# A change to a kernel

A Trainium2 kernel in Tile for eight cores. Each change is traced through the code before it is run; then its result is given, and at the end why.

## The inputs

From the reference program:

~~~python
D_MODEL = 1024
BATCH = 1
SEQ = 128
DEPTH = 2
DEC_BATCH = 1
DEC_SEQ = 512
PAST_LEN = 128
GRID_W = 64
CONV_W = 512
N_HEADS = 8
HEAD_DIM = 64
ATTN_W = N_HEADS * HEAD_DIM
POOL_W = 512
POOL_SIZES = (2, 4, 8, 16)
POOL_GROUP = POOL_W // len(POOL_SIZES)
N_BRANCH = 3
BRANCH_W = 512
WIN_H_MAX = 8
WIN_W = 16
Q_BLK_W = 16
K_BAND_W = Q_BLK_W + WIN_W
CTX_Q_BLOCK = 128
D_FF = 2816
CONV_K = 3
EPS = 1e-6
IN_W = 3 * CONV_W + 3 * ATTN_W + POOL_W + N_BRANCH * D_MODEL
kernel_name = "hybrid_diffusion_prefix_trunk_step"
F32 = jnp.float32
_drawn_inputs = setup_float32
def setup_float32(seed: int = 0) -> dict:
    key = jax.random.key(0)
    ks = jax.random.split(key, 24)
    nrm = jax.random.normal
    D = D_MODEL
    return {
        "x_prompt": nrm(ks[0], (BATCH, SEQ, D), F32),
        "x_sample": nrm(ks[1], (DEC_BATCH, DEC_SEQ, D), F32),
        "cache_kv": nrm(ks[2], (DEC_BATCH, DEPTH, 2, N_HEADS, PAST_LEN, HEAD_DIM), F32),
        "c": nrm(ks[3], (DEC_BATCH, D), F32),
        "c_ctx": nrm(ks[4], (D,), F32),
        "w_mod": nrm(ks[5], (DEPTH, D, 6 * D), F32) * (0.5 * D ** -0.5),
        "b_mod": nrm(ks[6], (DEPTH, 6 * D), F32) * 0.02,
        "g_norm1": 1.0 + 0.02 * nrm(ks[7], (DEPTH, D), F32),
        "g_norm2": 1.0 + 0.02 * nrm(ks[8], (DEPTH, D), F32),
        "w_in": nrm(ks[9], (DEPTH, D, IN_W), F32) * D ** -0.5,
        "conv_w": nrm(ks[10], (DEPTH, CONV_K, CONV_W), F32) * CONV_K ** -0.5,
        "rpb": nrm(ks[11], (DEPTH, N_HEADS, 2 * WIN_H_MAX - 1, 2 * WIN_W - 1), F32) * 0.1,
        "pool_w": nrm(ks[12], (DEPTH, len(POOL_SIZES), POOL_GROUP, POOL_GROUP), F32) * POOL_GROUP ** -0.5,
        "pool_scale": 1.0 + 0.02 * nrm(ks[13], (DEPTH, POOL_W), F32),
        "w_branch": nrm(ks[14], (DEPTH, N_BRANCH, BRANCH_W, D), F32) * BRANCH_W ** -0.5,
        "w_out": nrm(ks[15], (DEPTH, D, D), F32) * D ** -0.5,
        "ffn_w_up": nrm(ks[16], (DEPTH, D, 2 * D_FF), F32) * D ** -0.5,
        "ffn_conv": nrm(ks[17], (DEPTH, CONV_K, D_FF), F32) * CONV_K ** -0.5,
        "ffn_w_down": nrm(ks[18], (DEPTH, D_FF, D), F32) * D_FF ** -0.5,
        "g_final": 1.0 + 0.02 * nrm(ks[19], (D,), F32),
    }
def setup_float32(seed=0):
    import zlib
    import numpy as np
    out = dict(_drawn_inputs(seed))
    spreads = {}
    factors = {'cache_kv': 3.418,
     'g_norm1': 2.813,
     'g_norm2': 6.731,
     'rpb': 23.856,
     'pool_scale': 8.0,
     'g_final': 8.174}
    for name, (base, spread) in spreads.items():
        noise = np.random.default_rng([zlib.crc32(name.encode()), seed]).standard_normal(out[name].shape)
        drawn = base * np.exp(spread * noise) if base else spread * noise
        out[name] = __import__('jax').numpy.asarray(drawn.astype(out[name].dtype))
    for name, factor in factors.items():
        out[name] = (out[name] * factor).astype(out[name].dtype)
    return out
def setup_inputs():
    return {k: jnp.asarray(v).astype(jnp.bfloat16) for k, v in setup_float32(0).items()}
~~~

## The kernel

This version passes the check below. Parts that the changes do not touch are left out, as marked.

~~~python
import numpy as np
import ml_dtypes
import concourse.bass as bass
from concourse import mybir
ALL = ("core_a", "core_b", "hbm")
F32 = mybir.dt.float32
BF = mybir.dt.bfloat16
ACT = mybir.ActivationFunctionType
ALU = mybir.AluOpType
AX = mybir.AxisListType
G8 = [list(range(8))]
D = 1024
# ... lines 13 to 54 left out
def kernel(tc, ins, outs):
    import contextlib
    nc = tc.nc
    V, A, T = nc.vector, nc.scalar, nc.tensor
# ... lines 59 to 62 left out
    flip_tab = nc.inline_tensor(np.ascontiguousarray(np.eye(128, dtype=np.float32)[::-1]).astype(ml_dtypes.bfloat16), name="fliptab")
    rpb_pad = nc.dram_tensor("rpb_pad", [1024], BF)
    es = contextlib.ExitStack()
    with es:
        cp = es.enter_context(tc.sbuf_pool(name="const", bufs=1))
        wp = es.enter_context(tc.sbuf_pool(name="work", bufs=2))
        w1 = es.enter_context(tc.sbuf_pool(name="work1", bufs=1))
# ... lines 70 to 73 left out
        def psum_mm():
            return pmm.tile([128, 512], F32, name="mm")
        def psum_at():
            return pat.tile([128, 512], F32, name="at")
        def mm(out, lhsT, rhs, start, stop):
            return T.matmul(out, lhsT=lhsT, rhs=rhs, start=start, stop=stop, skip_group_check=True)
        AG = "R p f -> S p R f"
# ... lines 81 to 85 left out
        def exch(items, stream):
            with tc.collective(replica_groups=G8, shared_outs=[d for d, _, _ in items], sems=len(items), stream=stream) as cc:
                for k, (d, s, pat_) in enumerate(items):
                    sz = {"sizes": {"p": 16}} if "(p g)" in pat_ else {}
                    n = cc.remote_dma_broadcast_einops(d, s, remote_sem=cc.sems[k], repeat=pat_, **sz)
                    chain(nc.cur_bb.bb.instructions[-1])
                    cc.wait_inc(cc.sems[k], n, acquire=[d])
        def reduce_scatter(dst, src, stream):
            with tc.collective(replica_groups=G8, shared_outs=[dst], shared_ins=[src], sems=1, stream=stream) as cc:
                n = cc.remote_dma_broadcast_einops(dst, src, remote_sem=cc.sems[0], reduce="R p S f -> S p f", op=ALU.add)
# ... lines 96 to 98 left out
        def load(out, in_, depth=3, after=None):
# ... lines 100 to 108 left out
        A.dma_start(out=cR[0:1, :], in_=ins["c"][:, :])
        A.dma_start(out=cR[1:2, :], in_=ins["c_ctx"].rearrange("(o d) -> o d", o=1))
        ident = cp.tile([128, 128], BF, name="ident")
        A.dma_start(out=ident[:], in_=ident_tab[:, :])
        B2 = cp.tile([96, 128], BF, name="B2")
        A.dma_start(out=B2[:], in_=ins["b_mod"].rearrange("l (j d) -> (l j) d", d=128))
        R = cp.tile([64, 128], BF, name="R")
        V.memset(R[:], 0.0)
        A.dma_start(out=R[0:8, :], in_=ins["g_norm1"][0].rearrange("(k p) -> k p", p=128))
# ... lines 118 to 120 left out
        for q in range(2):
            load_wmod(0, q, depth=4)
        S, P = Stream(), Stream()
        xn = xp.tile([128, 5, 1024], BF, name="xall", offset=0)
        for t in range(4):
            load(xn[:, t, :], ins["x_sample"][0, t * 128:(t + 1) * 128, :], depth=4)
        load(xn[:, 4, :], ins["x_prompt"][0], depth=4)
        pid = nc.sync.partition_id()
        flip = cp.tile([128, 128], BF, name="flip")
# ... lines 130 to 132 left out
        def load_small():
            nc.sync.dma_start(out=R[9:11, :], in_=ins["g_norm2"][:, :])
            nc.sync.dma_start(out=R[11:12, :], in_=ins["g_final"].rearrange("(o d) -> o d", o=1))
            fc = ins["ffn_conv"].rearrange("l t d -> (l t) d")
            for m in range(3):
                w = 128 if m < 2 else 96
                nc.sync.dma_start(out=R[12 + 6 * m:18 + 6 * m, :w], in_=fc[:, m * 128:m * 128 + w])
# ... lines 140 to 146 stand in the diff
            st.h = cp.tile([128, 8, n], BF, name="h" + nm)
            st.u = [cp.tile([128, n + 2], BF, name="u%d" % m + nm) for m in range(3)]
            for t in st.u:
                nc.gpsimd.memset(t[:, 0:1], 0.0)
                nc.gpsimd.memset(t[:, n + 1:n + 2], 0.0)
            st.hm = cp.tile([64, n + 2], BF, name="hm" + nm)
            nc.gpsimd.memset(st.hm[:, 0:1], 0.0)
            nc.gpsimd.memset(st.hm[:, n + 1:n + 2], 0.0)
        wmf = wmod[0][:].rearrange("p j d -> p (j d)")
        xgs = [{k: wmf[:, o_:o_ + 8 * w_].rearrange("p (r f) -> p r f", r=8) for k, o_, w_ in (("A", 0, 256), ("B", 2048, 256), ("P", 4096, 128))},
               {k: cp.tile([128, 8, w_], BF, name="xg" + k)[:] for k, w_ in (("A", 258), ("B", 254), ("P", 128))}]
        ones = cp.tile([128, 128], BF, name="ones")
        V.memset(ones[:], 1.0)
        win, wbr, wout, wup, wdn, wp2, wb2, ckv, wbp, E, bmt = [], [], [], [], [], [], [], [], [], [], []
        for l in range(2):
            win.append(cp.tile([128, 8, 832], BF, name="win%d" % l))
            wbr.append(cp.tile([128, 2, 4, 128], BF, name="wbr%d" % l))
            wout.append(cp.tile([128, 8, 128], BF, name="wout%d" % l))
            wup.append(cp.tile([128, 8, 2, 352], BF, name="wup%d" % l))
            wdn.append(cp.tile([128, 3, 1024], BF, name="wdn%d" % l))
            wp2.append(wp2[0] if l else w1.tile([128, 4, 128], BF, name="wp2"))
            wb2.append(wb2[0] if l else w1.tile([128, 4, 128], BF, name="wb2"))
            ckv.append(cp.tile([128, 2, 64], BF, name="ckv%d" % l))
            wbp.append(cp.tile([128, 8, 128], BF, name="wbp%d" % l))
            E.append(cp.tile([128, 8, 48], BF, name="E%d" % l))
            bmt.append([cp.tile([128, 8, 32], BF, name="bm%d%d" % (l, v)) for v in range(3)])
        def load_win(l, secs, **kw):
            wi = ins["w_in"][l].rearrange("(k p) c -> p k c", p=128)
            for s in secs:
                if s < 7:
                    off = {0: 256, 3: 320, 1: 0, 4: 64, 2: 128, 5: 192, 6: 384}[s]
                    load(win[l][:, :, off:off + 64], wi[:, :, bass.ds(pid * 64 + s * 512, 64)], **kw)
                else:
                    b = s - 7
                    load(win[l][:, :, 448 + b * 128:576 + b * 128], wi[:, :, bass.ds(pid * 128 + 3584 + b * 1024, 128)], **kw)
                kw.pop("after", None)
# ... lines 183 to 190 left out
        def load_out(l, **kw):
            load(wout[l][:], ins["w_out"][l].rearrange("(k p) c -> p k c", p=128), **kw)
# ... lines 193 to 198 left out
        def load_dn(l, **kw):
            wd = ins["ffn_w_down"][l]
            for m in range(3):
                w = 128 if m < 2 else 96
                load(wdn[l][:w, m, :], wd[m * 128:m * 128 + w, :], **kw)
# ... lines 204 to 210 stand in the diff
            base = 32 + l * 465
# ... lines 212 to 224 stand in the diff
        load(xo[:, 0:4, :], ins["x_sample"][0, :, bass.ds(pid * 128, 128)].rearrange("(t p) d -> p t d", p=128))
        load(xo[:, 4, :], ins["x_prompt"][0, :, bass.ds(pid * 128, 128)])
        load_branch(0)
        load_out(0)
        pc = psum_at()
        pcb = pc[:].bitcast(BF)
        T.transpose(pcb[:, 0:2], cR[:, :], ident[0:2, 0:2])
# ... lines 232 to 235 left out
        V.tensor_scalar(cth[:], cth[:], 1.0, 0.5, ALU.add, ALU.mult)
# ... lines 237 to 240 left out
        msum, mod, av, gtv, shb, mg8 = [], [], [], [], [], []
        for l in range(2):
            msum.append(cp.tile([128, 6, 8, 2], F32, name="msum%d" % l))
            mod.append(cp.tile([128, 6, 2], F32, name="mod%d" % l))
            av.append(cp.tile([128, 2, 2], F32, name="av%d" % l))
            gtv.append(cp.tile([128, 2], F32, name="gtv%d" % l))
            shb.append(cp.tile([128, 2, 8, 2], BF, name="shb%d" % l))
            mg8.append(mg8[0] if l else [cp.tile([128, 8, 32], F32, name="mg8a"), cp.tile([128, 8, 64], F32, name="mg8b")])
        pidv = nc.vector.partition_id()
        def mods_send(l, q):
            ps = psum_at()
            lo, hi = (0, 16) if q == 0 else (16, 48)
            for jk in range(lo, hi):
                mm(ps[:, 2 * (jk - lo):2 * (jk - lo) + 2], wmod[l][:, jk, :], cT[:], True, True)
            w = 2 * (hi - lo)
            mp = w1.tile([128, w], F32, name="mp%d" % q)
            V.tensor_copy(mp[:], ps[:, 0:w])
            exch([(mg8[l][q][:], mp[:], AG)], "M")
        def mods_recv(l, q):
            lo, hi = (0, 16) if q == 0 else (16, 48)
            ms = msum[l][:].rearrange("p j k s -> p (j k s)")[:, 2 * lo:2 * hi]
            V.tensor_reduce(ms, mg8[l][q][:].rearrange("p r c -> p c r"), axis=AX.X, op=ALU.add)
            mj = msum[l][:].rearrange("p j k s -> p (j k) s")[:, lo:hi, :]
            V.tensor_tensor(mj, mj, bT[:, 48 * l + lo:48 * l + hi].unsqueeze(2).broadcast_to([128, hi - lo, 2]), ALU.add)
        def mods_own(l):
            V.tensor_copy(mod[l][:].unsqueeze(2), msum[l][:, :, bass.ds(pidv, 1), :])
            for i in range(2):
                g = C[:, G1O:G1O + 1] if i == 0 else C[:, G2O + l:G2O + l + 1]
                if (l, i) != (0, 0):
                    V.tensor_scalar(av[l][:, i, :], mod[l][:, 1 + 3 * i, :], 1.0, g, ALU.add, ALU.mult)
                    V.tensor_copy(shb[l][:, i, :, :], msum[l][:, 3 * i, :, :])
            V.tensor_scalar(gtv[l][:], mod[l][:, 2, :], 0.5, None, ALU.mult)
        bias = [[cp.tile([128, 6, 2], F32, name="bias%d%d" % (l, i)) for i in range(2)] for l in range(2)]
# ... lines 274 to 276 left out
        def make_bias(l, i):
# ... lines 278 to 292 left out
            else:
                pv = ps[:, 0:12].rearrange("p (h t s) -> p h t s", h=2, t=3)
# ... lines 295 to 297 left out
        def make_pool_w(l):
# ... lines 299 to 335 left out
        def norm_x(st, key, lo, hi, a):
            n = hi - lo
            x = st.x[:, lo:hi]
            A.activation(sqb[key][:, :n], x, ACT.Square)
            xa = w1.tile([128, 258], BF, name="xa" + key)
            V.tensor_scalar(xa[:, :n], x, a, None, ALU.mult)
            return xa
        def norm_send(q_, key, n, xa):
            nb = (n + 127) // 128
            ps = psum_at()
            for q in range(nb):
                mm(ps[:, q:q + 1], sqb[key][:, 128 * q:128 * q + 128], ones[:, 0:1], True, True)
            row = w1.tile([128, 3], F32, name="row" + key)
            V.tensor_copy(row[:, :nb], ps[:, 0:nb])
            exch([(sss[q_][key][:, :, 0:nb], row[:, 0:nb], AG), (xgs[q_][key][:, :, :n], xa[:, :n], AG)], key)
        def norm_stats(q_, key, n):
            nb = (n + 127) // 128
            tot = wp.tile([128, 3], F32, name="ntot")
            V.tensor_reduce(tot[:, :nb], sss[q_][key][:, :, 0:nb].rearrange("p r q -> p q r"), axis=AX.X, op=ALU.add)
            y = newton_rsqrt(tot[:, :nb], nb, 1.0 / D)
            dgs = w1.tile([128, NB[key], 128], BF, name="dgs" + key)
            for q in range(nb):
                w = min(128, n - 128 * q)
                V.tensor_scalar(dgs[:, q, :w], ident[:, :w], y[:, q:q + 1], None, ALU.mult)
            return dgs
        def norm_apply(q_, st, key, lo, hi, dgs):
# ... lines 362 to 370 left out
        def gemm(ps, lhs, rhs, ks=8):
            for k in range(ks):
                r = mm(ps, lhs(k), rhs(k), k == 0, k == ks - 1)
            return r
        def sm_head(ps, ncols):
            nmx = wp.tile([128, 1], F32, name="nmx")
            V.tensor_reduce(nmx[:], ps[:, :ncols], axis=AX.X, op=ALU.max, negate=True)
            pr = wp.tile([128, 384], BF, name="pr")
            sm = wp.tile([128, 1], F32, name="smx")
            A.activation(pr[:, :ncols], ps[:, :ncols], ACT.Exp, bias=nmx[:], accum_out=sm[:])
            return pr, sm
        def sm_norm(sm):
            rc = wp.tile([128, 1], F32, name="rc")
            V.reciprocal(rc[:], sm[:])
            dg = wp.tile([128, 128], BF, name="dg")
            V.tensor_scalar(dg[:], ident[:], rc[:], None, ALU.mult)
            return dg
        def sm_tr(pr, dg, ncols):
            pp = psum_at()
            for t in range(ncols // 128):
                mm(pp[:, t * 128:(t + 1) * 128], pr[:, t * 128:(t + 1) * 128], dg[:], True, True)
            pT = wp.tile([128, 384], BF, name="pT")
            A.copy(pT[:, :ncols], pp[:, :ncols])
            return pT
        def win_sec(st, l, ps, s, lo, hi, p0=0):
            return gemm(ps[:, p0 + lo:p0 + hi], lambda k: win[l][:, k, s * 128:s * 128 + 128], lambda k: st.h[:, k, lo:hi])
        def region(st, nm, shape, off):
            return xp.tile(shape, BF, name=nm, offset=off)
        def conv_y(st, l, pbq, q0):
# ... lines 400 to 403 left out
            cv = w1.tile([64, n], BF, name="cv" + nm)
# ... lines 405 to 408 left out
        def pool_pz(st, l, ps, c0):
            for t in range(st.nt):
                for k in range(8):
                    mm(ps[:, c0 + t * 64:c0 + (t + 1) * 64], st.h[:, k, t * 128:(t + 1) * 128], win[l][:, k, 384:448], k == 0, k == 7)
        def pool_band(st, pzs):
            n = st.n
            pd = psum_mm()
            tb = 0 if st.i == 0 else 4
            for t in range(st.nt):
                lo, hi = max(0, 128 * t - 8), min(n, 128 * t + 136)
                mm(pd[0:64, lo:hi], pzs[:, t, :], btab[:, tb + t, 0:hi - lo], t == 0, t == st.nt - 1)
            pl = w1.tile([128, n // 2], BF, name="pl" + st.nm)
            for hf in range(2):
                A.copy(pl[64 * hf:64 * hf + 64, :], pd[0:64, hf * (n // 2):(hf + 1) * (n // 2)])
            return pl
        def pool_proj(st, l, plg, outs_):
            for r in range(8):
                for hf in range(2):
                    mm(outs_[hf], wbp[l][64 * hf:64 * hf + 64, r, :], plg[64 * hf:64 * hf + 64, r, :], r == 0, r == 7)
        HALF = "R (p g) f -> S (R p) g f"
        def gates(st, l, b_):
            n, i, nm = st.n, st.i, st.nm
# ... lines 431 to 458 stand in the diff
                load_dn(1)
            vb = w1.tile([128, 4, 8, 32], BF, name="vb")
            pa_ = phv[64:128, :]
            for j0 in range(2):
# ... lines 463 to 487 stand in the diff
                sc = psum_at()
                mm(sc[:, 0:256], flip[:], bmt[l][v][:].rearrange("p a b -> p (a b)"), True, False)
                ql = qT[64:128, 128 * j:128 * j + 128]
                kr = ck[64:128, :].rearrange("p (r c) -> p r c", c=64)[:, :, kb:kb + 32]
# ... lines 492 to 589 stand in the diff
            V.tensor_tensor(m1[:], t2[:], t0[:], ALU.add)
            p1 = psum_mm()
            for q in range(2):
                for a in range(4):
                    mm(p1[:].rearrange("p (r c) -> p r c", r=8)[:, :, 32 * q:32 * q + 32], wbr[l][:, 1, a, :],
                       S.atg[q][:, a, :].rearrange("p (r c) -> p r c", r=8), a == 0, a == 3)
            t1 = w1.tile([128, 512], BF, name="gt1S")
            m2 = w1.tile([128, 512], BF, name="m2S")
            mgs = []
            for q, s_ in enumerate((slice(0, 258), slice(258, 512))):
                w_ = s_.stop - s_.start
                V.scalar_tensor_tensor(t1[:, s_], S.g[1][:, s_], 1.0, p1[:, s_], ALU.add, ALU.mult)
                V.tensor_tensor(m2[:, s_], m1[:, s_], t1[:, s_], ALU.add)
# ... lines 603 to 608 stand in the diff
            for o in copsP:
                o()
            cgP = region(P, "cgP", [128, 4, 128], 22592)
            plgP = region(P, "plgP", [128, 8, 64], 23616)
            atgP = region(P, "atgP", [128, 4, 128], 24640)
            exch([(plgP[:], plP[:], AG), (atgP[:], atP[:], HALF), (cgP[:], cvP[:], HALF)], "P")
            for b_ in range(3):
# ... lines 616 to 636 stand in the diff
            ts = []
            for b_ in (2, 1, 0):
                t = w1.tile([128, 128], BF, name="gt%dP" % b_)
                if b_ < 2:
                    V.scalar_tensor_tensor(t[:], P.g[b_][:], 1.0, pq[:, b_ * 128:(b_ + 1) * 128], ALU.add, ALU.mult)
                else:
                    V.scalar_tensor_tensor(t[:, 0:64], P.g[b_][:, 0:64], 1.0, pq[:, 256:320], ALU.add, ALU.mult)
                    V.scalar_tensor_tensor(t[:, 64:128], P.g[b_][:, 64:128], 1.0, pq2[:, 320:384], ALU.add, ALU.mult)
                ts.append(t)
            m1P = w1.tile([128, 128], BF, name="m1P")
            V.tensor_tensor(m1P[:], ts[0][:], ts[1][:], ALU.add)
            m2P = w1.tile([128, 128], BF, name="m2P")
# ... lines 649 to 663 stand in the diff
            st, ulo, uhi, lo, hi = CH[key]
            n, i, b = hi - lo, st.i, bias[l][1]
            acts = []
            for m in range(3):
                w = 128 if m < 2 else 96
                pu = psum_mm()
                r = gemm(pu[:w, :uhi - ulo], lambda k: wup[l][:, k, 0, m * 128:m * 128 + w], lambda k: st.h[:, k, ulo:uhi])
                u = st.u[m]
                A.activation(u[:w, 1 + ulo:1 + uhi], pu[:w, :uhi - ulo], ACT.Identity, bias=b[:w, m, i:i + 1])
                pv = psum_mm()
                gemm(pv[:w, :n], lambda k: wup[l][:, k, 1, m * 128:m * 128 + w], lambda k: st.h[:, k, lo:hi])
                cw = lambda t: C[0:w, FCV + 6 * m + 3 * l + t:FCV + 1 + 6 * m + 3 * l + t]
                t0 = wp.tile([128, 258], BF, name="t0")
                V.tensor_scalar(t0[:w, :n], u[:w, lo:hi], cw(0), None, ALU.mult)
                V.scalar_tensor_tensor(t0[:w, :n], u[:w, lo + 1:hi + 1], cw(1), t0[:w, :n], ALU.mult, ALU.add)
                V.scalar_tensor_tensor(t0[:w, :n], u[:w, lo + 2:hi + 2], cw(2), t0[:w, :n], ALU.mult, ALU.add)
                ge = wp.tile([128, 258], BF, name="ge")
                A.activation(ge[:w, :n], t0[:w, :n], ACT.Gelu_apprx_tanh)
                ac = w1.tile([128, 256], BF, name="ac%d%s" % (m, key))
                V.scalar_tensor_tensor(ac[:w, :n], pv[:w, :n], b[:w, 3 + m, i:i + 1], ge[:w, :n], ALU.add, ALU.mult)
                acts.append(ac)
                if m == 0:
                    first[key] = r
# ... lines 687 to 709 stand in the diff
        def ffn_res(l, key):
            st, _, _, lo, hi = CH[key]
            if key != "B":
                st.x2 = w1.tile([128, st.n], F32, name="x2" + st.nm)
            V.scalar_tensor_tensor(st.x2[:, lo:hi], st.dst[key][:], mod[l][:, 5, st.i:st.i + 1], st.x[:, lo:hi], ALU.mult, ALU.add)
        fin_pending = []
        def final_send(st, t, key):
            sl = slice(t * 128, (t + 1) * 128)
            xf = wp.tile([128, 128], BF, name="xf")
            V.tensor_scalar(xf[:], st.x2[:, sl], C[:, GFO:GFO + 1], None, ALU.mult)
            sq = wp.tile([128, 128], BF, name="sqf")
            A.activation(sq[:], st.x2[:, sl], ACT.Square)
            px = psum_at()
            mm(px[:, 256:257], sq[:], ones[:, 0:1], True, True)
            T.transpose(px[:].bitcast(BF)[:, 0:128], xf[:], ident[:])
# ... lines 725 to 745 left out
        ptb = pt[:].bitcast(BF)
# ... lines 747 to 764 left out
        def half_t(q, kp):
            px = psum_at() if kp % 2 else psum_mm()
            for kk in range(2):
                for t in range(2):
                    k = 2 * kp + kk
                    mm(px[:, kk * 256 + t * 128:kk * 256 + (t + 1) * 128], xn[:, 2 * q + t, k * 128:(k + 1) * 128], dg0[:, 2 * q + t, :], True, True)
            return px
        def half_e(q, kp, px, eng):
            for kk in range(2):
                k = 2 * kp + kk
                o_, i_ = S.h[:, k, 256 * q:256 * q + 256], px[:, kk * 256:kk * 256 + 256]
                if eng == "A":
                    A.activation(o_, i_, ACT.Identity, bias=sh(k, 0), scale=a0[:, k, 0:1])
                else:
                    V.tensor_scalar(o_, i_, a0[:, k, 0:1], sh(k, 0), ALU.mult, ALU.add)
# ... lines 780 to 784 left out
        mods_recv(0, 0)
        V.scalar_tensor_tensor(a0[:], msum[0][:, 1, :, :], 1.0, C[:, G1F:G1F + 8].unsqueeze(2).broadcast_to([128, 8, 2]), ALU.add, ALU.mult)
        pA = [half_t(0, kp) for kp in range(4)]
        for kp in range(4):
# ... lines 789 to 798 stand in the diff
                px = psum_at()
                for kk in range(4):
                    k = 4 * hf + kk
                    mm(px[:, kk * 128:(kk + 1) * 128], xn[:, 4, k * 128:(k + 1) * 128], dg0[:, 4, :], True, True)
                for kk in range(4):
                    k = 4 * hf + kk
                    if hf:
                        A.activation(P.h[:, k, :], px[:, kk * 128:(kk + 1) * 128], ACT.Identity, bias=sh(k, 1), scale=a0[:, k, 1:2])
                    else:
                        V.tensor_scalar(P.h[:, k, :], px[:, kk * 128:(kk + 1) * 128], a0[:, k, 1:2], sh(k, 1), ALU.mult, ALU.add)
        def late_consts():
            pt2 = psum_at()
# ... lines 811 to 817 stand in the diff
            for st, t0_ in ((S, 0), (P, 4)):
                px = psum_at()
                pxb = px[:].bitcast(BF)
                for t in range(st.nt):
# ... lines 822 to 850 stand in the diff
                    load_win(1, (1, 4, 2, 5, 0, 3, 6, 7, 8, 9), depth=2)
# ... lines 852 to 862 stand in the diff
            if l == 0:
# ... lines 864 to 878 stand in the diff
                ffn_res(0, "B")
# ... lines 880 to 896 stand in the diff
                final_send(S, 2, "B0")
                final_send(S, 3, "B1")
                final_recv()
                ffn_res(1, "P")
                final_send(P, 0, "P0")
                for _ in range(3):
                    final_recv()
~~~

## The check

Each version is built for the chip and then run in the instruction-level simulator with its race detector on. The run must end, and the outputs must be finite and agree with the reference within bounds. A version can fail by a data race, a semaphore race, a deadlock, NaN or inf, wrong values, a read of memory that it has not written, or a refusal by the build. The simulator fills memory that was never written with NaN and refuses most reads of bytes that still belong to an earlier tile. Tile gives a tile its slot at its first write; tiles of one tag take their slots in the order in which the code first writes them, while other ready work may be reordered; a deadlock over slots is found when the kernel is built. The race detector takes semaphore waits and drains, with what follows from them, as order. Queue order serves between TensorE's matmuls and transposes, except in the row-tile case below; on another engine it does not order a compute instruction's write after an earlier compute instruction's read, whatever the distance. It also counts as data races, when nothing orders them, two engines on one PSUM bank and 32-partition quadrant, reads included; two matmuls from different row tiles of one tiling mode into one bank and quadrant; and two Pool instructions in which different Q7 cores both read or both write the same 16 partitions, the cores being counted from each operand's start partition. A wait on an engine's compute instruction covers its earlier compute instructions. Most reads of SBUF or PSUM bytes last written under another tensor's name are refused, padding included.

## Change 1, to the kernel above

~~~diff
--- before.py
+++ after.py
@@ -140,7 +140,6 @@
             nc.sync.dma_start(out=R[30:38, :], in_=ins["pool_scale"].rearrange("l (g e) -> (l g) e", g=4))
             nc.sync.dma_start(out=R[38:44, :64], in_=ins["conv_w"].rearrange("l t d -> (l t) d"))
             nc.sync.dma_start(out=R[8:9, :], in_=ins["g_norm1"][1:2, bass.ds(pid * 128, 128)])
-            nc.sync.dma_start(out=flip[:], in_=flip_tab[:, :])
         G1F, G1O, G2O, GFO, FCV, PSC, CVW = 0, 8, 9, 11, 12, 30, 38
         for st, n, i, nm in ((S, 512, 0, "S"), (P, 128, 1, "P")):
             st.n, st.i, st.nm, st.nt = n, i, nm, n // 128
@@ -204,7 +203,7 @@
                 kw.pop("after", None)
         load_win(0, (1, 4, 2, 5, 0, 3), depth=4)
         nc.sync.dma_start(out=rpb_pad[:].rearrange("(o f) -> o f", o=1), in_=rp1[:])
-        load_win(0, (6,), depth=4)
+        load_win(0, (6, 9), depth=4)
         mtab = cp.tile([128, 3, 32], BF, name="mtab")
         nc.sync.dma_start(out=mtab[:].rearrange("p a b -> p (a b)"), in_=mask_tab[:, :])
         def load_E(l):
@@ -212,13 +211,15 @@
             for r in range(8):
                 src = bass.AP(rpb_pad, base + r * 31 - 16, [[1, 16], [31, 8], [1, 48]])
                 nc.sync.dma_start(out=E[l][16 * r:16 * r + 16, :, :], in_=src)
+        nc.sync.dma_start(out=flip[:], in_=flip_tab[:, :])
         load_E(0)
         btab = cp.tile([128, 5, 144], BF, name="btab")
         pidh = nc.sync.snap(pid // 2)
         load(btab[:].rearrange("p a b -> p (a b)"), pool_tab[bass.ds(pidh, 1), :, :].rearrange("o p f -> (o p) f"))
         load_ckv(0)
-        load_win(0, (9, 7, 8), depth=4)
+        load_win(0, (7,), depth=4)
         load_small()
+        load_win(0, (8,), depth=4)
         for q in range(2, 6):
             load_wmod(0, q, depth=4)
         xo = win[1][:].rearrange("p k c -> p (k c)")[:, 0:640].rearrange("p (t d) -> p t d", t=5)
@@ -431,28 +432,48 @@
             pg = psum_mm()
             g = w1.tile([128, n], BF, name="g%d" % b_ + nm)
             st.g[b_] = g
-            def piece(ks):
+            def piece(ks, lo=0, hi=n):
                 for k in ks:
-                    mm(pg[:, :n], win[l][:, k, 448 + b_ * 128:576 + b_ * 128], st.h[:, k, :], k == 0, k == 7)
+                    mm(pg[:, lo:hi], win[l][:, k, 448 + b_ * 128:576 + b_ * 128], st.h[:, k, lo:hi], k == 0, k == 7)
             def fin():
                 A.activation(g[:], pg[:, :n], ACT.Tanh, bias=hb[l][:, b_, i:i + 1], scale=0.5)
             return piece, fin
-        def mixer(l, norm_b, norm_p, mid):
+        def mixer(l, norm_b, norm_p, hooks):
+            run = lambda k: hooks.get(k, lambda: None)()
             b = bias[l][0]
-            pck, phv, pbq = psum_mm(), psum_mm(), psum_mm()
+            S.g, P.g = [None] * 3, [None] * 3
+            pck, pbq, phv = psum_mm(), psum_mm(), psum_mm()
             cb = 256
             win_sec(S, l, pck, 0, 0, cb)
+            if l == 0:
+                norm_b[0]()
+            win_sec(S, l, pbq, 2, 0, cb)
             win_sec(S, l, phv, 1, 0, cb)
-            win_sec(S, l, pbq, 2, 0, cb)
-            norm_b()
+            if l == 0:
+                norm_b[1]()
+            else:
+                norm_b()
+            ga, fa = gates(S, l, 2)
+            if l == 1:
+                ga(range(8), 0, cb)
             r = win_sec(S, l, pck, 0, cb, 512)
+            ck = w1.tile([128, 512], BF, name="ckS")
+            A.activation(ck[:], pck[:], ACT.Identity, bias=b[:, 0, 0:1])
             if l == 0:
                 load_up(0, after=r)
                 load_dn(0)
                 load_E(1)
                 make_biasmask(1)
-            ck = w1.tile([128, 512], BF, name="ckS")
-            A.activation(ck[:], pck[:], ACT.Identity, bias=b[:, 0, 0:1])
+                norm_p()
+            win_sec(S, l, pbq, 2, cb, 512)
+            qT = w1.tile([128, 512], BF, name="qTS")
+            V.tensor_scalar(qT[64:128, :].rearrange("p (j r q) -> p r j q", j=4, r=8),
+                            pbq[64:128, :].rearrange("p (r j q) -> p r j q", r=8, j=4), b[64:128, 2, 0:1], 0.125, ALU.add, ALU.mult)
+            ptv = psum_at()
+            pvb = ptv[:].bitcast(BF)
+            T.transpose(pvb[0:64, 512:640], ckv[l][:, 0, :], ident[:])
+            ktc = w1.tile([128, 128], BF, name="ktc")
+            V.tensor_copy(ktc[64:128, :], pvb[0:64, 512:640])
             r = win_sec(S, l, phv, 1, cb, 512)
             if l == 1:
                 load_up(1, after=r)
@@ -463,25 +484,6 @@
                 o_ = vb[64:128, j0::2, :, :]
                 i_ = bass.AP(pa_.tensor, pa_.offset + 8 * j0, [list(pa_.ap[0]), [24, 2], [64, 8], [1, 32]])
                 A.activation(o_, i_, ACT.Identity, bias=b[64:128, 1, 0:1])
-            win_sec(S, l, pbq, 2, cb, 512)
-            norm_p()
-            V.scalar_tensor_tensor(S.hm[:, 1:513], phv[0:64, :], b[0:64, 1, 0:1], ck[0:64, :], ALU.add, ALU.mult)
-            qT = w1.tile([128, 512], BF, name="qTS")
-            V.tensor_scalar(qT[64:128, :].rearrange("p (j r q) -> p r j q", j=4, r=8),
-                            pbq[64:128, :].rearrange("p (r j q) -> p r j q", r=8, j=4), b[64:128, 2, 0:1], 0.125, ALU.add, ALU.mult)
-            pz = psum_mm()
-            pool_pz(S, l, pz, 0)
-            pzs = w1.tile([128, 4, 64], BF, name="pzsS")
-            A.copy(pzs[:].rearrange("p t c -> p (t c)"), pz[:, :256])
-            ptv = psum_at()
-            pvb = ptv[:].bitcast(BF)
-            T.transpose(pvb[0:64, 512:640], ckv[l][:, 0, :], ident[:])
-            ktc = w1.tile([128, 128], BF, name="ktc")
-            for j in range(4):
-                for hf in range(2):
-                    vv = vb[64:128, j, 4 * hf:4 * hf + 4, :].rearrange("p r c -> p (r c)")
-                    T.transpose(pvb[:, (2 * j + hf) * 64:(2 * j + hf + 1) * 64], vv, ident[64:128, 64:128])
-            V.tensor_copy(ktc[64:128, :], pvb[0:64, 512:640])
             def score(j):
                 kb = min(max(16 * j - 8, 0), 32)
                 v = (0, 1, 1, 2)[j]
@@ -492,98 +494,85 @@
                 mm(sc[:, 0:256], ql, kr, False, False)
                 mm(sc[:, 256:384], ql, ktc[64:128, :], False, True)
                 return sc
-            po = [None]
+            po = [None, None]
             vn = w1.tile([128, 8, 64], BF, name="vnS")
             def pv(j, pT):
                 for t in range(3):
                     vt = vn[:, 2 * j + t, :] if t < 2 else ckv[l][:, 1, :]
-                    mm(po[0][64:128, j * 128:(j + 1) * 128], vt, pT[:, t * 128:(t + 1) * 128], t == 0, t == 2)
-            h0 = sm_head(score(0), 384)
-            h1 = sm_head(score(1), 384)
-            V.tensor_copy(vn[:].rearrange("p t c -> p (t c)"), pvb[:, 0:512])
+                    mm(po[j // 2][64:128, (j % 2) * 128:(j % 2) * 128 + 128], vt, pT[:, t * 128:(t + 1) * 128], t == 0, t == 2)
+            at = w1.tile([64, 512], BF, name="atS")
+            def at_out(q):
+                V.tensor_copy(at[:, q * 256:(q + 1) * 256].rearrange("p (r j q) -> p r j q", r=8, j=2),
+                              po[q][64:128, 0:256].rearrange("p (j r q) -> p r j q", j=2, r=8))
+                exch([(S.atg[q][:], at[:, q * 256:(q + 1) * 256], HALF)], "AB"[q])
             plg = region(S, "plgS", [128, 8, 256], 0)
             S.atg = [region(S, "atg%dS" % q, [128, 4, 256], 4096 + 2048 * q) for q in range(2)]
             cvg = region(S, "cvgS", [128, 4, 512], 8192)
-            cops, cv = conv_y(S, l, pbq, 0)
-            S.g, P.g = [None] * 3, [None] * 3
+            h0 = sm_head(score(0), 384)
+            h1 = sm_head(score(1), 384)
+            V.scalar_tensor_tensor(S.hm[:, 1:513], phv[0:64, :], b[0:64, 1, 0:1], ck[0:64, :], ALU.add, ALU.mult)
+            pz = psum_mm()
+            pool_pz(S, l, pz, 0)
             d0 = sm_norm(h0[1])
+            pzs = w1.tile([128, 4, 64], BF, name="pzsS")
+            A.copy(pzs[:].rearrange("p t c -> p (t c)"), pz[:, :256])
+            ptw = psum_mm()
+            pwb = ptw[:].bitcast(BF)
+            for j in range(4):
+                for hf in range(2):
+                    vv = vb[64:128, j, 4 * hf:4 * hf + 4, :].rearrange("p r c -> p (r c)")
+                    T.transpose(pwb[:, (2 * j + hf) * 64:(2 * j + hf + 1) * 64], vv, ident[64:128, 64:128])
             T0 = sm_tr(h0[0], d0, 384)
+            V.tensor_copy(vn[:].rearrange("p t c -> p (t c)"), pwb[:, 0:512])
+            h2 = sm_head(score(2), 384)
             pl = pool_band(S, pzs)
             exch([(plg[:], pl[:], AG)], "C")
-            ga, fa = gates(S, l, 2)
-            ga(range(0, 4))
+            d1 = sm_norm(h1[1])
+            if l == 0:
+                ga(range(0, 4))
+            else:
+                ga(range(0, 8), cb, 512)
+                norm_p()
             po[0] = psum_mm()
             pv(0, T0)
-            h2 = sm_head(score(2), 384)
+            T1 = sm_tr(h1[0], d1, 384)
+            cops, cv = conv_y(S, l, pbq, 0)
             cops[0]()
-            ga(range(4, 8))
-            d1 = sm_norm(h1[1])
-            T1 = sm_tr(h1[0], d1, 384)
+            h3 = sm_head(score(3), 384)
+            d2 = sm_norm(h2[1])
+            if l == 0:
+                ga(range(4, 8))
+            pv(1, T1)
+            at_out(0)
             fa()
+            T2 = sm_tr(h2[0], d2, 384)
             cops[1]()
             gb, fb = gates(S, l, 0)
             gb(range(0, 4))
-            pv(1, T1)
-            h3 = sm_head(score(3), 384)
+            d3 = sm_norm(h3[1])
+            po[1] = psum_mm()
+            pv(2, T2)
+            T3 = sm_tr(h3[0], d3, 384)
+            cops[2]()
             gb(range(4, 8))
-            at = w1.tile([64, 512], BF, name="atS")
-            def at_out(q):
-                V.tensor_copy(at[:, q * 256:(q + 1) * 256].rearrange("p (r j q) -> p r j q", r=8, j=2),
-                              po[0][64:128, q * 256:(q + 1) * 256].rearrange("p (j r q) -> p r j q", j=2, r=8))
-                exch([(S.atg[q][:], at[:, q * 256:(q + 1) * 256], HALF)], "AB"[q])
-            d2 = sm_norm(h2[1])
-            T2 = sm_tr(h2[0], d2, 384)
-            cops[2]()
-            pp_ = psum_mm()
-            for s in range(3):
-                win_sec(P, l, pp_, s, 0, 128, 128 * s)
+            fb()
+            pv(3, T3)
             cops[3]()
             exch([(cvg[:], cv[:], HALF)], "C")
-            at_out_done = False
-            pv(2, T2)
-            d3 = sm_norm(h3[1])
-            T3 = sm_tr(h3[0], d3, 384)
-            pool_pz(P, l, pp_, 384)
-            fb()
-            pv(3, T3)
-            at_out(0)
             at_out(1)
-            ckP = w1.tile([128, 128], BF, name="ckP")
-            A.activation(ckP[:], pp_[:, 0:128], ACT.Identity, bias=b[:, 0, 1:2])
-            pzsP = w1.tile([128, 1, 64], BF, name="pzsP")
-            A.copy(pzsP[:].rearrange("p t c -> p (t c)"), pp_[:, 384:448])
-            qTP = w1.tile([128, 128], BF, name="qTP")
-            V.tensor_scalar(qTP[64:128, :], pp_[64:128, 256:384], b[64:128, 2, 1:2], 0.125, ALU.add, ALU.mult)
-            vT = w1.tile([128, 128], BF, name="vTP")
-            V.tensor_scalar(vT[64:128, :], pp_[64:128, 128:256], b[64:128, 1, 1:2], None, ALU.add)
-            V.scalar_tensor_tensor(P.hm[:, 1:129], pp_[0:64, 128:256], b[0:64, 1, 1:2], ckP[0:64, :], ALU.add, ALU.mult)
             gc, fc_ = gates(S, l, 1)
             gc(range(0, 8))
-            scP = psum_at()
-            mm(scP[:, 0:128], qTP[64:128, :], ckP[64:128, :], True, True)
-            hP = sm_head(scP, 128)
-            ptp = psum_at()
-            ptb = ptp[:].bitcast(BF)
-            T.transpose(ptb[:, 0:64], ckP[64:128, :], ident[64:128, 64:128])
-            T.transpose(ptb[:, 64:128], vT[64:128, :], ident[64:128, 64:128])
-            kv = w1.tile([128, 2, 64], BF, name="kvP")
-            V.tensor_copy(kv[:].rearrange("p t c -> p (t c)"), ptb[:, 0:128])
-            P.kv = kv
-            plP = pool_band(P, pzsP)
-            mid()
+            fc_()
+            make_pool_w(l)
+            run("own")
             p2 = [psum_mm(), psum_mm()]
             pool_proj(S, l, plg, [p[:, :256] for p in p2])
-            fc_()
-            dP = sm_norm(hP[1])
-            TP = sm_tr(hP[0], dP, 128)
             t2 = w1.tile([128, 512], BF, name="gt2S")
             for hf in range(2):
                 V.scalar_tensor_tensor(t2[:, 256 * hf:256 * hf + 256], S.g[2][:, 256 * hf:256 * hf + 256], 1.0, p2[hf][:, :256], ALU.add, ALU.mult)
             p0 = psum_mm()
             for a in range(4):
                 mm(p0[:], wbr[l][:, 0, a, :], cvg[:, a, :], a == 0, a == 3)
-            poP = psum_at()
-            mm(poP[64:128, 0:128], kv[:, 1, :], TP[:, 0:128], True, True)
             t0 = w1.tile([128, 512], BF, name="gt0S")
             V.scalar_tensor_tensor(t0[:], S.g[0][:], 1.0, p0[:], ALU.add, ALU.mult)
             m1 = w1.tile([128, 512], BF, name="m1S")
@@ -603,6 +592,48 @@
                 mg = region(S, "mg%dS" % q, [128, 8, w_], 12288 + 4128 * q)
                 exch([(mg[:], m2[:, s_], AG)], "AB"[q])
                 mgs.append(mg)
+            pp_ = psum_mm()
+            for s in range(3):
+                win_sec(P, l, pp_, s, 0, 128, 128 * s)
+            pool_pz(P, l, pp_, 384)
+            ckP = w1.tile([128, 128], BF, name="ckP")
+            A.activation(ckP[:], pp_[:, 0:128], ACT.Identity, bias=b[:, 0, 1:2])
+            pzsP = w1.tile([128, 1, 64], BF, name="pzsP")
+            A.copy(pzsP[:].rearrange("p t c -> p (t c)"), pp_[:, 384:448])
+            qTP = w1.tile([128, 128], BF, name="qTP")
+            V.tensor_scalar(qTP[64:128, :], pp_[64:128, 256:384], b[64:128, 2, 1:2], 0.125, ALU.add, ALU.mult)
+            vT = w1.tile([128, 128], BF, name="vTP")
+            V.tensor_scalar(vT[64:128, :], pp_[64:128, 128:256], b[64:128, 1, 1:2], None, ALU.add)
+            V.scalar_tensor_tensor(P.hm[:, 1:129], pp_[0:64, 128:256], b[0:64, 1, 1:2], ckP[0:64, :], ALU.add, ALU.mult)
+            plP = pool_band(P, pzsP)
+            scP = psum_at()
+            mm(scP[:, 0:128], qTP[64:128, :], ckP[64:128, :], True, True)
+            hP = sm_head(scP, 128)
+            ptp = psum_at()
+            ptb = ptp[:].bitcast(BF)
+            T.transpose(ptb[:, 0:64], ckP[64:128, :], ident[64:128, 64:128])
+            T.transpose(ptb[:, 64:128], vT[64:128, :], ident[64:128, 64:128])
+            kv = w1.tile([128, 2, 64], BF, name="kvP")
+            V.tensor_copy(kv[:].rearrange("p t c -> p (t c)"), ptb[:, 0:128])
+            P.kv = kv
+            dP = sm_norm(hP[1])
+            run("mods")
+            x1 = w1.tile([128, 512], F32, name="x1S")
+            pm, pm2 = psum_mm(), psum_mm()
+            xold = S.x
+            S.x = x1
+            gemm(pm[:, 0:258], lambda k: wout[l][:, k, :], lambda k: mgs[0][:, k, :])
+            V.scalar_tensor_tensor(x1[:, 0:258], pm[:, 0:258], gtv[l][:, 0:1], xold[:, 0:258], ALU.mult, ALU.add)
+            xaA = norm_x(S, "A", 0, 258, av[l][:, 1, 0:1])
+            gemm(pm2[:, 0:254], lambda k: wout[l][:, k, :], lambda k: mgs[1][:, k, :])
+            norm_send(1, "A", 258, xaA)
+            V.scalar_tensor_tensor(x1[:, 258:512], pm2[:, 0:254], gtv[l][:, 0:1], xold[:, 258:512], ALU.mult, ALU.add)
+            xaB = norm_x(S, "B", 258, 512, av[l][:, 1, 0:1])
+            norm_send(1, "B", 254, xaB)
+            make_bias(l, 1)
+            TP = sm_tr(hP[0], dP, 128)
+            poP = psum_at()
+            mm(poP[64:128, 0:128], kv[:, 1, :], TP[:, 0:128], True, True)
             atP = w1.tile([64, 128], BF, name="atP")
             V.tensor_copy(atP[:], poP[64:128, 0:128])
             copsP, cvP = conv_y(P, l, pp_, 256)
@@ -616,21 +647,12 @@
                 g_, f_ = gates(P, l, b_)
                 g_(range(8))
                 f_()
-            make_bias(l, 1)
-            x1 = w1.tile([128, 512], F32, name="x1S")
-            pm, pm2 = psum_mm(), psum_mm()
-            xold = S.x
-            S.x = x1
-            gemm(pm[:, 0:258], lambda k: wout[l][:, k, :], lambda k: mgs[0][:, k, :])
-            V.scalar_tensor_tensor(x1[:, 0:258], pm[:, 0:258], gtv[l][:, 0:1], xold[:, 0:258], ALU.mult, ALU.add)
-            xaA = norm_x(S, "A", 0, 258, av[l][:, 1, 0:1])
-            gemm(pm2[:, 0:254], lambda k: wout[l][:, k, :], lambda k: mgs[1][:, k, :])
-            norm_send(1, "A", 258, xaA)
-            V.scalar_tensor_tensor(x1[:, 258:512], pm2[:, 0:254], gtv[l][:, 0:1], xold[:, 258:512], ALU.mult, ALU.add)
-            xaB = norm_x(S, "B", 258, 512, av[l][:, 1, 0:1])
+            def p_branch():
+                p_branch_(l, plgP, atgP, cgP)
+            return p_branch
+        def p_branch_(l, plgP, atgP, cgP):
             pq, pq2 = psum_mm(), psum_mm()
             pool_proj(P, l, plgP, [pq[:, 256:320], pq2[:, 320:384]])
-            norm_send(1, "B", 254, xaB)
             for b_, src_ in ((1, atgP), (0, cgP)):
                 for a in range(4):
                     mm(pq[:, b_ * 128:(b_ + 1) * 128], wbr[l][:, b_, a, :], src_[:, a, :], a == 0, a == 3)
@@ -649,15 +671,16 @@
             V.tensor_tensor(m2P[:], m1P[:], ts[2][:], ALU.add)
             mgP = region(P, "mgP", [128, 8, 128], 20544)
             exch([(mgP[:], m2P[:], AG)], "P")
-            def p_out():
-                pmP = psum_at()
-                gemm(pmP[:, 0:128], lambda k: wout[l][:, k, :], lambda k: mgP[:, k, :])
-                x1P = w1.tile([128, 128], F32, name="x1P")
-                V.scalar_tensor_tensor(x1P[:], pmP[:, 0:128], gtv[l][:, 1:2], P.x[:], ALU.mult, ALU.add)
-                P.x = x1P
-                xaP = norm_x(P, "P", 0, 128, av[l][:, 1, 1:2])
-                norm_send(1, "P", 128, xaP)
-            return p_out
+            P.mg = mgP
+        def p_out(l):
+            mgP = P.mg
+            pmP = psum_at()
+            gemm(pmP[:, 0:128], lambda k: wout[l][:, k, :], lambda k: mgP[:, k, :])
+            x1P = w1.tile([128, 128], F32, name="x1P")
+            V.scalar_tensor_tensor(x1P[:], pmP[:, 0:128], gtv[l][:, 1:2], P.x[:], ALU.mult, ALU.add)
+            P.x = x1P
+            xaP = norm_x(P, "P", 0, 128, av[l][:, 1, 1:2])
+            norm_send(1, "P", 128, xaP)
         CH = {"A": (S, 0, 258, 0, 256), "B": (S, 258, 512, 256, 512), "P": (P, 0, 128, 0, 128)}
         first = {}
         def ffn_up(l, key, hooks={}):
@@ -687,23 +710,34 @@
                 if m in hooks:
                     hooks[m]()
             return acts
-        def ffn_down(l, key, acts):
+        def ffn_down(l, key, acts, pre=None, post=None):
             st, _, _, lo, hi = CH[key]
             n = hi - lo
             per = 512 // n
             dsrc = region(st, "dsrc" + key, [128, 8, n], {"A": 0, "B": 4096, "P": 8192}[key])
+            pds = []
+            def evac(g):
+                o_ = dsrc[:, g * per:(g + 1) * per, :].rearrange("p s f -> p (s f)")
+                if g % 2:
+                    V.tensor_copy(o_, pds[g][:])
+                else:
+                    A.copy(o_, pds[g][:])
             for g in range(8 // per):
                 pd = psum_mm()
+                pds.append(pd)
                 for q in range(per):
                     s_ = g * per + q
                     for m in range(3):
                         w = 128 if m < 2 else 96
                         mm(pd[:, q * n:(q + 1) * n], wdn[l][0:w, m, s_ * 128:(s_ + 1) * 128], acts[m][:w, :n], m == 0, m == 2)
-                o_ = dsrc[:, g * per:(g + 1) * per, :].rearrange("p s f -> p (s f)")
-                if g % 2:
-                    V.tensor_copy(o_, pd[:])
-                else:
-                    A.copy(o_, pd[:])
+                if pre is None:
+                    evac(g)
+                elif g == 2:
+                    evac(0)
+                    pre()
+            if pre is not None:
+                for g in range(1, 8 // per):
+                    evac(g)
             st.dst = getattr(st, "dst", {})
             st.dst[key] = w1.tile([128, n], BF, name="ddst" + key)
             reduce_scatter(st.dst[key][:], dsrc[:], "R" + key)
@@ -789,10 +823,15 @@
             half_e(0, kp, pA[kp], "AAAV"[kp])
         rows(2, 4)
         sq_v(4)
-        def start_b():
-            pB = [half_t(1, kp) for kp in range(4)]
-            for kp in range(4):
-                half_e(1, kp, pB[kp], "VAVA"[kp])
+        pB = []
+        def start_b0():
+            pB.extend(half_t(1, kp) for kp in range(2))
+            half_e(1, 0, pB[0], "V")
+            half_e(1, 1, pB[1], "A")
+        def start_b1():
+            pB.extend(half_t(1, kp) for kp in range(2, 4))
+            half_e(1, 2, pB[2], "V")
+            half_e(1, 3, pB[3], "A")
             rows(4, 5)
         def start_p():
             for hf in range(2):
@@ -811,7 +850,6 @@
             ptb2 = pt2[:].bitcast(BF)
             T.transpose(ptb2[:, 0:64], R[:, :], ident[0:64, 0:64])
             V.tensor_copy(C[:], ptb2[:, 0:64])
-            mods_send(0, 1)
         make_biasmask(0)
         kvgs = [cp.tile([128, 8, 128], BF, name="kvg%d" % l) for l in range(2)]
         def own_x():
@@ -822,29 +860,27 @@
                     T.transpose(pxb[:, t * 128:(t + 1) * 128], xo[:, t0_ + t, :], ident[:])
                 st.x = w1.tile([128, st.n], F32, name="x2" + st.nm)
                 V.tensor_copy(st.x[:], pxb[:, :st.n])
-        def bmid():
-            own_x()
-            make_pool_w(0)
-            mods_recv(0, 1)
-            mods_own(0)
         def npp0():
             start_p()
             late_consts()
+        def own0():
+            own_x()
+            mods_send(0, 1)
         hold = {}
         for l in range(2):
             if l == 0:
-                p_out = mixer(0, start_b, npp0, bmid)
+                p_branch = mixer(0, (start_b0, start_b1), npp0, {"own": own0, "mods": lambda: (mods_recv(0, 1), mods_own(0))})
             else:
                 norm_apply(0, S, "A", 0, 256, hold["A"])
                 def nb():
                     norm_apply(0, S, "B", 256, 512, norm_stats(0, "B", 256))
                 def npp():
                     norm_apply(0, P, "P", 0, 128, norm_stats(0, "P", 128))
-                p_out = mixer(1, nb, npp, lambda: None)
+                p_branch = mixer(1, nb, npp, {})
             norm_apply(1, S, "A", 0, 258, norm_stats(1, "A", 258))
             hold["B"] = norm_stats(1, "B", 254)
-            def hk0():
-                p_out()
+            def hkA0():
+                norm_apply(1, S, "B", 258, 512, hold["B"])
                 if l == 0:
                     for q in range(6):
                         load_wmod(1, q, depth=2, after=first["A"] if q == 0 else None)
@@ -852,11 +888,13 @@
                     load_ckv(1)
                     load_branch(1)
                     load_out(1)
-            ga_ = ffn_up(l, "A", {0: hk0, 1: lambda: norm_apply(1, S, "B", 258, 512, hold["B"])})
-            exch([(kvgs[l][:], P.kv[:].rearrange("p v d -> p (v d)"), AG)], "M")
-            def hkB0():
-                hold["P"] = norm_stats(1, "P", 128)
-            gb_ = ffn_up(l, "B", {0: hkB0, 2: lambda: norm_apply(1, P, "P", 0, 128, hold["P"])})
+            def hkA2():
+                p_branch()
+                exch([(kvgs[l][:], P.kv[:].rearrange("p v d -> p (v d)"), AG)], "M")
+            ga_ = ffn_up(l, "A", {0: hkA0, 2: hkA2})
+            def hkB2():
+                p_out(l)
+            gb_ = ffn_up(l, "B", {2: hkB2})
             for v in range(2):
                 nc.sync.dma_start(out=outs[2][0, l, v].rearrange("h p d -> p h d"),
                                   in_=kvgs[l][:].rearrange("p h (v d) -> p h v d", v=2)[:, :, v, :])
@@ -864,15 +902,17 @@
                 mods_send(1, 0)
                 mods_send(1, 1)
             ffn_down(l, "A", ga_)
+            norm_apply(1, P, "P", 0, 128, norm_stats(1, "P", 128))
             if l == 0:
                 gp_ = ffn_up(l, "P", {1: lambda: (mods_recv(1, 0), mods_recv(1, 1), mods_own(1))})
-                ffn_res(0, "A")
-                xs = S.x
-                S.x = S.x2
-                xaA = norm_x(S, "A", 0, 256, av[1][:, 0, 0:1])
-                S.x = xs
-                norm_send(0, "A", 256, xaA)
-                ffn_down(0, "B", gb_)
+                def preA():
+                    ffn_res(0, "A")
+                    xs = S.x
+                    S.x = S.x2
+                    xaA = norm_x(S, "A", 0, 256, av[1][:, 0, 0:1])
+                    S.x = xs
+                    norm_send(0, "A", 256, xaA)
+                ffn_down(0, "B", gb_, preA)
                 ffn_down(0, "P", gp_)
                 make_bias(1, 0)
                 hold["A"] = norm_stats(0, "A", 256)
@@ -880,17 +920,17 @@
                 S.x = S.x2
                 xaB = norm_x(S, "B", 256, 512, av[1][:, 0, 0:1])
                 norm_send(0, "B", 256, xaB)
-                make_pool_w(1)
                 ffn_res(0, "P")
                 P.x = P.x2
                 xaP = norm_x(P, "P", 0, 128, av[1][:, 0, 1:2])
                 norm_send(0, "P", 128, xaP)
             else:
                 gp_ = ffn_up(l, "P")
-                ffn_res(1, "A")
-                final_send(S, 0, "A0")
-                final_send(S, 1, "A1")
-                ffn_down(1, "B", gb_)
+                def preA():
+                    ffn_res(1, "A")
+                    final_send(S, 0, "A0")
+                    final_send(S, 1, "A1")
+                ffn_down(1, "B", gb_, preA)
                 ffn_down(1, "P", gp_)
                 final_recv()
                 ffn_res(1, "B")
~~~

### Trace

1. Hunks in order.
 - The `flip` load leaves `load_small` and goes just before `load_E(0)`. Section 9 of `win[0]` joins section 6, 7 goes before `load_small()`, 8 after it.
 - `gates.piece` gains `lo, hi`. The `mixer` head reorders `pck, pbq, phv`, splits `norm_b`, moves `norm_p`, and moves `qT`, `ptv` and `ktc` up.
 - The middle: `po` becomes two banks, V transposes move to a new bank `ptw`, conv, gates and softmax are interleaved anew, `make_pool_w` enters the mixer, and P work goes behind S's merge.
 - The S output projection and norm sends move before P's attention tail. `p_branch`/`p_out` become hooks of `ffn_up`.
 - `ffn_down` gains `pre`/`post`. `start_b` is split, `mods_send(0,1)` goes to `own0`, `mods_recv`/`mods_own` to the "mods" hook.

2. Loads. `win[0]` sections issued: 1,4,2,5,0,3, then 6,9, then 7, then 8, which makes ten, each once. `flip` is written before the first `mm(sc[:, 0:256], flip[:], ...)`, and now earlier than before. `R` is still filled by `load_small()` before `late_consts` transposes it. Nothing is left unwritten.

3. Layer 0 start. `start_b0` runs `half_t(1,0)` (mm bank) and `half_t(1,1)` (at bank) and evacuates both; `start_b1` does kp 2 and 3. Together they write `S.h[:, 0..7, 256:512]`, as k = 2·kp+kk. Does `win_sec(S, l, pck, 0, cb, 512)` read before that? It stands after `norm_b[1]()`. `rows(4, 5)` closes `start_b1`, and `start_p` reads `dg0[:, 4, :]` later. The halves 0:256 of `pck`, `pbq`, `phv` read only columns written before the mixer.

4. Accumulation flags. For layer 1 `ga(range(8), 0, cb)` writes `pg` columns 0:256, start at k=0 and stop at k=7; the later `ga(range(0, 8), cb, 512)` starts again. The Trainium skill's PSUM page says a first matmul clears the bits of the whole bank, not the data. The first half is complete by then, so its sums stay. In layer 0 the calls 0..3 and 4..7 form one group over 0:512. `S.g, P.g` are set to lists before `gates` stores into them.

5. `po`. pv(0) writes `po[0][64:128, 0:128]`, pv(1) 128:256, pv(2) `po[1]` 0:128, pv(3) 128:256. `at_out(q)` reads `po[q][64:128, 0:256]` as j=2, r=8, q=16, 256 elements, and follows pv(1) for q=0, pv(3) for q=1. `po[1] = psum_mm()` precedes pv(2). Indices agree.

6. `ptw`. Eight transposes from `vb[64:128]`, each [64,128] to [128,64], fill bf16 columns 0:512 of the 1024 in the bank. All start at partition 64, so they share one row tile; `vn` copies 0:512 afterwards. `ptv` keeps only columns 512:640 on partitions 0:64, all of which `ktc` takes. Score's K=64 matmuls keep one row tile as well. `pool_proj` keeps its two row tiles in separate banks (`p2[0]`/`p2[1]`, `pq`/`pq2`).

7. Can slots of bufs=2 tags form a cycle? `pr`: h0, h1, then h2 needs h0's reader T0, which is written before h2; h3 needs T1, also before it. `dg`: d2 needs T0, d3 needs T1. `pT`: T2 needs pv(0), T3 needs pv(1); both precede. `smx`: h2 needs d0, h3 needs d1, both earlier. `hP`/`dP` wait for TP, with no other user of those tags printed between them.

8. PSUM mm slots. The count is in left-out lines. The former `start_b` had `pck, phv, pbq` plus two `half_t` banks written before any evacuation in code order, but that alone does not fix the count. In the new order long holders are `pbq` (until conv), `pg` of gate 2, `po[0]`, and later `pp_`. `pz` is freed by `pzs`, `ptw` by `vn`, `pd` by `pl`, `phv` by `vb` and `S.hm`; the readers of the first three need no later mm bank. `pg` needs only `S.h`. `po[0]` needs T1, which uses at banks whose readers are free. At the widest dependency, `po[0]` with `pbq` and `pg`, three are held. In layer 1 `pck, pbq, phv, pg` coexist, and `ck` frees `pck` without a newer mm bank. `nb` comes before `ga`; how many banks `norm_apply` takes is left out. `p_branch_` holds `pq, pq2`, as formerly. No cycle appears.

9. `ffn_down` with `pre`, key B: per=2, four groups. At g=2 `evac(0)` then `preA`; after g=3, evac 1, 2, 3. All four quarters of `dsrcB` are written before `reduce_scatter`. `preA` reads `st.dst["A"]`, set by `ffn_down(l, "A")`, and `av[1]`, set by `mods_own(1)` in `ffn_up(l,"P")` beforehand. It restores `S.x` to x1, so `ffn_res(0,"B")` reads x1 columns 256:512. With `pre` None each group is evacuated in turn.

10. Fixed regions. plgS 0–4096, atg 4096–8192, cvg 8192–12288, mg0 to 16416, mg1 to 20480, mgP 20544–22592, cgP to 23616, plgP to 24640, atgP to 25664; dsrcA/B/P 0–10240. `xall` covers 0–10240 and its last reads are `half_t` and `start_p`. In layer 0 `norm_p` stands before the first `plg` exchange, so no reader of `xn` comes later. dsrcA follows `pool_proj(S)`; dsrcP at 8192 follows the `cvg` matmuls. P's regions, now read during the FFN, overlap no dsrc.

11. Moved values. `own_x` sets `S.x`/`P.x` in "own", before `xold = S.x`. `mods_send(0,1)` precedes `mods_recv(0,1)`, and `gtv`, `av`, `shb` come before the x1 update and `make_bias(l, 1)`. `mods_own` needs C from `late_consts`, run in `norm_p`. `xo` lies in `win[1]`; `load_win(1)` is in `hkA0`, after. `wp2` is shared: `make_pool_w(0)` reads it before `load_branch(1)` in `hkA0`, and `make_pool_w(1)` runs in the second mixer. `xgs[0]` lies over `wmod[0]`, and both `mods_send(0,1)` and `mods_send(1,1)` precede `norm_send(0, "A")`.

12. Hooks. `hkA0` writes `S.h` 258:512 while `ffn_up A` reads 0:258. `p_branch` sets `P.mg` in hook 2 of A; `p_out` reads it in hook 2 of B; `norm_stats(1,"P")` follows `ffn_down A`, and `norm_apply` writes `P.h` before `ffn_up P`. `conv_y(P)` still has `pp_` and `P.hm`. `P.kv` is written in the mixer before the "M" exchange.

13. Collectives. On stream M the order is mods, kvg, mods for layer 1; A and B carry atg, mg, norm; P carries branch, merge, norm. No exchange depends on one later in code, and all cores trace the same order. The bodies of `chain` and part of `reduce_scatter` are left out.

14. Weighing. The riskiest new access is the exchange into `plgS` over `xall`, closed by `norm_p()` standing earlier in layer 0; next is the mm slot pressure, where no cycle appears. The expectation is that the version passes, with residual risk of a slot or collective cycle in unprinted lines.

Verdict before the run: it passes the check (chance of passing: 80 in 100).

### Result

The version passed the check.

## Why change 1 passed

A near version read memory that it had not written, or went out of bounds:

~~~text
concourse.bass_interp.WorkerFailure: Worker process crashed during simulation: 2 (exit code 1), 3 (exit code 1), 4 (exit code 1), 5 (exit code 1), 6 (exit code 1), 7 (exit code 1)
Worker 2 raised RuntimeError: Attempt to read data for sbuf tensor gtv0_252 (id: 62) accessed memory that's uninitialized
(The other workers' errors are in this exception's `raised`, and on stderr.)
~~~

From that version to this one:

~~~diff
--- before.py
+++ after.py
@@ -618,4 +618,5 @@
             P.kv = kv
             dP = sm_norm(hP[1])
+            run("mods")
             x1 = w1.tile([128, 512], F32, name="x1S")
             pm, pm2 = psum_mm(), psum_mm()
@@ -869,7 +870,5 @@
         for l in range(2):
             if l == 0:
-                p_branch = mixer(0, (start_b0, start_b1), npp0, {"own": own0})
-                mods_recv(0, 1)
-                mods_own(0)
+                p_branch = mixer(0, (start_b0, start_b1), npp0, {"own": own0, "mods": lambda: (mods_recv(0, 1), mods_own(0))})
             else:
                 norm_apply(0, S, "A", 0, 256, hold["A"])
~~~

The weakest place is the per-core modulation vector `gtv[l]`. `V.scalar_tensor_tensor(x1[:, 0:258], pm[:, 0:258], gtv[l][:, 0:1], ...)` stands inside `mixer`, as it did before the change; what the change takes out of the old `mid()` call is the work that writes its input. `gtv[0]` is written only in `mods_own`, by `V.tensor_scalar(gtv[l][:], mod[l][:, 2, :], 0.5, ...)`.

In the near version `mods_recv(0, 1)` and `mods_own(0)` stood after the `mixer(0, ...)` call. The x1 update therefore read a tile with no earlier write, and the simulator stopped with `gtv0_252` "accessed memory that's uninitialized".

Here `run("mods")` stands just before `x1 = w1.tile(...)`, and layer 0's hook calls `mods_recv(0, 1), mods_own(0)`. It also precedes the read of `av[0]` in `norm_x` and the call `make_bias(l, 1)`. Its input is sent by `mods_send(0, 1)` in the earlier "own" hook. Layer 1 passes `{}`, but `mods_own(1)` already ran in `ffn_up(l, "P", ...)` of layer 0.

Tile takes an access's dependencies from the accesses that the code writes before it, so a read written ahead of its only producer has no write to wait for. In the old kernel, `mid()` called `bmid`, with `mods_own(0)`, before the x1 update.

On a chip. No chip run of this version is shown, and a pass in the simulator leaves that open.

The trace in hindsight. The forecast was right. Step 11 decided it: it names `gtv` and `av` written before the x1 update. Step 14 ranked `plgS` and slot pressure as the riskiest places instead.

Step 8 is false where it calls three banks at `po[0]` the widest point: in layer 0 `half_t(1, 2)` in `start_b1` takes an mm bank while `pck`, `pbq` and `phv` are all still unread, which makes four, and step 8's own layer 1 list `pck, pbq, phv, pg` is four as well. The pool depth is left out, so step 8 partly guesses; the build settles that no slot deadlock arises. Step 13 rested on the left-out `chain`. Step 2's "Nothing is left unwritten" covers only the loads.

To carry over. When a call that writes per-layer tiles moves to another hook or out of a function, find every reader of those tiles and check that the call still stands earlier in code order, in every layer.
